# A change to a kernel

A Trainium2 kernel in Tile. Each change is traced through the code before it is run; then its result is given, and at the end why.

## The inputs

From the reference program:

~~~python
D_MODEL = 1024
BATCH = 1
SEQ = 512
DEPTH = 1
CTX_LEN = 256
GRID_W = 64
N_MIXERS = 3
CHUNK = 64
Q_BLOCK = 128
EPS = 1e-6
GDN_HEADS = 8
GDN_DK = D_MODEL // GDN_HEADS
GDN_DV = D_MODEL // GDN_HEADS
GDN_CONV = 5
GDN_IN = 2 * GDN_HEADS * GDN_DK + 2 * GDN_HEADS * GDN_DV + 4 * GDN_HEADS
MLSTM_HEADS = 8
MLSTM_DQK = D_MODEL // (2 * MLSTM_HEADS)
MLSTM_DV = D_MODEL // MLSTM_HEADS
MLSTM_IN = 2 * MLSTM_HEADS * MLSTM_DQK + 2 * MLSTM_HEADS * MLSTM_DV + 4 * MLSTM_HEADS
ATTN_HEADS = 8
ATTN_KV_HEADS = 2
ATTN_GROUP = ATTN_HEADS // ATTN_KV_HEADS
ATTN_DH = D_MODEL // ATTN_HEADS
ATTN_IN = (ATTN_HEADS + 2 * ATTN_KV_HEADS) * ATTN_DH
ROPE_THETA = 10000.0
FFN_DIM = ((8 * D_MODEL // 3 + 127) // 128) * 128
FFN_CONV = 3
F32 = jnp.float32
DEPTH_2 = 2
MEM_LEN = 256
MASK_VALUE = -1e30
TINY = 1e-30
A_HEADS = 8
A_NOPE = 64
A_ROPE = 32
A_V = 64
A_Q_RANK = 384
A_KV_RANK = 256
A_QBLOCK = 128
B_HEADS = 8
B_DK = 128
B_DV = 64
B_CHUNK = 16
C_HEADS = 8
C_KV_HEADS = 2
def setup_inputs(seed=0):
    out = dict(first_inputs(seed))
    for name, value in second_inputs(seed + 1).items():
        if name != "x":
            out[name + "_2"] = value
    return out
def setup_inputs(seed=0):
    import zlib
    import numpy as np
    out = dict(_drawn_inputs(seed))
    spreads = {}
    factors = {'c_ctx': 3.87,
     'norm1_g': 5.922,
     'norm2_g': 5.338,
     'ffn_conv_b': 8.0,
     'gdn_norm_g': 8.0,
     'a_gq_2': 8.0,
     'a_gkv_2': 8.0,
     'b_gout_2': 6.671,
     'c_sink_2': 8.0,
     'g_x_2': 8.0,
     'g_mem_2': 8.0,
     'g_ffn_2': 2.676,
     'g_final_2': 2.821}
    for name, (base, spread) in spreads.items():
        noise = np.random.default_rng([zlib.crc32(name.encode()), seed]).standard_normal(out[name].shape)
        drawn = base * np.exp(spread * noise) if base else spread * noise
        out[name] = jnp.asarray(drawn.astype(out[name].dtype))
    for name, factor in factors.items():
        out[name] = (out[name] * factor).astype(out[name].dtype)
    return out
~~~

## The kernel

This version passes the check below. Parts that the changes do not touch are left out, as marked.

~~~python
import math
from contextlib import ExitStack, contextmanager
import numpy as np
import concourse.bass as bass
import concourse.tile as tile
from concourse import mybir
F32 = mybir.dt.float32
F32R = mybir.dt.float32r
BF16 = mybir.dt.bfloat16
I32 = mybir.dt.int32
AF = mybir.ActivationFunctionType
ALU = mybir.AluOpType
AX = mybir.AxisListType
PSUM = bass.MemoryType.PSUM
DRAM = bass.MemoryType.DRAM
P = 128
D = 1024
S = 512
# ... lines 19 to 21 left out
class Prog:
    WR, WH = 3, 2
    def __init__(self, tc, ctx, ins):
        self.tc = tc
        self.nc = tc.nc
        self.ins = ins
# ... lines 28 to 45 stand in the diff
            else:
                self.sm = pool
            yield pool
            self.sm, self.sp = old
    def t(self, tag, bufs, cols=512, dtype=F32, keep=False, pool=None):
        pool = pool or (self.sp if keep else self.sm)
        return pool.tile([P, cols], dtype, tag=tag, name=self.nm(tag), bufs=bufs)
    def xt(self, dtype=F32R):
        return self.xp.tile([P, 512], dtype, tag="X", name=self.nm("X"), bufs=16)
    def small(self, shape, tag, bufs, dtype=F32, pool=None):
        return (pool or self.sm).tile(shape, dtype, tag=tag, name=self.nm(tag), bufs=bufs)
# ... lines 57 to 72 stand in the diff
        i = self.cnt.get(key, 0)
        self.cnt[key] = i + 1
# ... lines 75 to 87 left out
    def split(self, src, tag, bufs, scale=None, n=512, le="v", keep=False, pool=None):
# ... lines 89 to 99 left out
        raw = self.wp.tile([P, 1024], F32, tag="wraw", name=self.nm("wr"), bufs=self.WR)[:, :src.shape[-1]]
# ... lines 101 to 104 left out
        hi = self.wp.tile([P, 1024], F32R, tag="whi", name=self.nm("wh"), bufs=self.WH)[:, :F]
# ... lines 106 to 109 left out
    def wload(self, name, b, F):
        return self.wload_cols(name, b, 0, F)
    WHI_SEQ = "a"
    WLO_SEQ = "v"
    def mm3(self, ps, w, x, start, stop):
        nc = self.nc
        wh, wl = w
        xh, xl = x
        nc.tensor.matmul(ps, wh, xh, start=start, stop=False)
        nc.tensor.matmul(ps, wh, xl, start=False, stop=False)
        nc.tensor.matmul(ps, wl, xh, start=False, stop=stop)
    def gemm_block(self, ps, w, X, C, c0, kt, n=512, k0=0, first=True, last=True):
# ... lines 122 to 127 left out
    def strip(self, name, b, X, n=512):
        ps = self.ps()[:, :n]
        self.gemm_block(ps, self.wload(name, b, 1024), X, P, 0, 8, n=n)
        return ps
    def rows_gemm(self, name, b0, X, pst):
        nc = self.nc
        for kb in range(4):
            wh, wl = self.wload(name, b0 + kb, 1024)
            for t, ps in enumerate(pst):
                for k in range(2):
                    xh, xl = X[kb * 2 + k]
                    s, f = kb == 0 and k == 0, kb == 3 and k == 1
                    c = slice(k * 512, k * 512 + 512)
                    ts = slice(t * P, t * P + P)
                    nc.tensor.matmul(ps, xh[:, ts], wh[:, c], start=s, stop=False)
                    nc.tensor.matmul(ps, xh[:, ts], wl[:, c], start=False, stop=False)
                    nc.tensor.matmul(ps, xl[:, ts], wh[:, c], start=False, stop=f)
# ... lines 145 to 155 left out
        self.cstt = self.cst.tile([P, self.ins["cst"].shape[1]], F32, tag="cstt", name="cstt")
# ... lines 157 to 168 left out
    def rsqrt(self, src, n, y, m, t, parts=1):
        nc = self.nc
        w = src.shape[-1] // parts
        cols = [tuple(a[:, i * w:i * w + w] for a in (src, y, m, t)) for i in range(parts)]
        for s_, y_, m_, t_ in cols:
            if parts == 1:
                nc.scalar.activation(y_, s_, AF.Ln, scale=1.0 / n, bias=self.eps[:y.shape[0]])
            nc.vector.tensor_scalar(m_, s_, 1.0 / n, EPS, ALU.mult, ALU.add)
            if parts > 1:
                nc.scalar.activation(y_, m_, AF.Ln)
            nc.scalar.activation(y_, y_, AF.Exp, scale=-0.5)
        for s_, y_, m_, t_ in cols:
            nc.vector.scalar_tensor_tensor(t_, y_, -0.5, m_, ALU.mult, ALU.mult)
            nc.vector.tensor_tensor(t_, t_, y_, ALU.mult)
            nc.vector.scalar_tensor_tensor(y_, t_, 1.5, y_, ALU.add, ALU.mult)
        return y
    def rsqrt_small(self, src, n, width):
        y, m, t = (self.sp.tile([P, 16], F32, tag="rq" + c, name=self.nm("rq"), bufs=4)[:, :width] for c in "ymt")
        return self.rsqrt(src, n, y, m, t), m
    def square_add(self, acc, x, last=False, scale=1.0):
        nc = self.nc
        n = x.shape[-1]
        sq = self.t("sq", 3, keep=True)[:, :n]
        nc.scalar.activation(sq, x, AF.Square, scale=scale)
# ... lines 193 to 197 left out
        ps = self.ps("a")[:, :width]
        self.nc.tensor.matmul(ps, self.ones, acc, start=True, stop=True)
# ... lines 200 to 202 left out
        ps = self.ps("a")[:, :ntile]
# ... lines 204 to 210 left out
        nc.scalar.activation(a, a, AF.Ln, bias=self.one)
# ... lines 212 to 214 left out
def blocks(w, cols, C, kt=None):
# ... lines 216 to 233 left out
def rope_tables():
    half = 16
    inv = (np.float32(10000.0) ** (-np.arange(half, dtype=np.float32) / np.float32(half))).astype(np.float32)
# ... lines 237 to 256 left out
def second_constants():
# ... lines 258 to 264 left out
    big = np.stack([cos, sin, ssin, np.concatenate([onehot, mask, np.zeros((95, 512), np.float32)])]).astype(np.float32)
# ... lines 266 to 269 left out
    st = np.ones(512, np.float32)
# ... lines 271 to 285 left out
    order, at = [], {}
    def put(name, cols):
        at[name] = len(order) // 128
# ... lines 289 to 310 left out
def second_arrays(ins):
# ... lines 312 to 318 left out
    order, at = w2cols()
    for l in range(2):
# ... lines 321 to 335 left out
        out[f"w_out{l}"] = blocks(g["w_out"][l], np.arange(1024), 128)
        out[f"x_wq{l}"] = blocks(g["x_wq"][l], np.arange(1024), 128)
# ... lines 338 to 344 stand in the diff
        out[f"f_w2{l}"] = blocks(g["f_w2"][l], np.arange(1024), 128)
    return out
def second_vectors(v, ins):
    g = {k[:-2]: np.asarray(a) for k, a in ins.items() if k.endswith("_2")}
    for l in range(2):
        for n in ("g_mix", "a_gq", "a_gkv", "g_x", "g_mem", "g_ffn"):
            v.add(f"{n}{l}", fcols(g[n][l]))
        v.add(f"gout{l}", np.concatenate([g["b_gout"][l]] * 2).reshape(128, 1))
# ... lines 353 to 356 left out
def first_arrays(ins):
# ... lines 358 to 362 left out
    cols = []
    for h in range(8):
        for part in (1, 0, 2):
# ... lines 366 to 394 left out
    same = (i[:, None] // 64) == (i[None, :] // 64)
# ... lines 396 to 411 left out
def mem_norm(p, raw, new, tmp):
    nc = p.nc
    p.mem_rk = p.cst.tile([P, 256], F32, tag="mem_rk", name="mem_rk")
    p.mem_rc = p.cst.tile([P, 2], F32, tag="mem_rc", name="mem_rc")
    S = []
    for k in range(0, 8, 2):
        sq = new()
        nc.scalar.activation(sq, pairs(p, raw(), k), AF.Square)
        S += [sq[:, :256], sq[:, 256:]]
    ps = p.ps()
# ... lines 422 to 429 left out
    p.kd = [[p.dram([P, 512], "kd") for h in range(4)] for l in range(2)]
    p.vd = [[[p.dram([P, 512], "vd") for n in range(2)] for t in range(2)] for l in range(2)]
def mem_split(p, l, raw, new):
    X = []
    for k in range(0, 8, 2):
        r, hi, lo = pairs(p, raw(), k), new(), new()
        for i in range(2):
            c = slice(i * 256, i * 256 + 256)
            g = p.col(f"g_mem{l}")[:, k + i:k + i + 1]
            p.nc.scalar.activation(hi[:, c], r[:, c], AF.Identity, scale=g)
            p.nc.vector.scalar_tensor_tensor(lo[:, c], r[:, c], g, f32(hi[:, c]), MULT, SUB)
            X.append((hi[:, c], lo[:, c]))
    return X
def mem_keys(p, l, X, m, out):
    ps = p.strip(f"x_wk{l}", m, X, n=256)
# ... lines 445 to 456 stand in the diff
    for dst, src in ((t5, p.ins["big"][3]), (rel[0], p.ins["rel"][0]), (rel[1], p.ins["rel"][1])):
        nc.sync.dma_start(dst, src)
    def rest():
        p.relrow = []
        for h in range(8):
# ... lines 462 to 464 left out
            row = new()
# ... lines 466 to 475 left out
def lower_bounds(p):
    nc = p.nc
    d, pz, na, sp = (p.cst.tile([P, 16], F32, tag=f"lb_{n}", name=f"lb_{n}") for n in ("d", "pz", "na", "sp"))
# ... lines 479 to 482 left out
    nc.scalar.activation(sp, na, AF.Ln, bias=p.one)
# ... lines 484 to 503 left out
    def __init__(self, p, gain, keep=False):
        self.p, self.gain, self.keep = p, gain, keep
        self.acc = None
        self.pre = None
        self.X, self.x, self.xd = [], [], []
# ... lines 509 to 529 left out
        self.last = p.square_add(None, x)
# ... lines 531 to 536 left out
    def done(self, cols=False):
        p = self.p
        p.xd = self.xd
        p.X = self.X
# ... lines 541 to 550 left out
    ps = p.strip(name, b, p.X)
# ... lines 552 to 554 left out
def softmax_rows(p, src, scale, negm, den, width, pool=None):
    pr = p.t("e", 3, 512, pool=pool)[:, :width]
    p.nc.scalar.activation(pr, src, AF.Exp, bias=negm, scale=scale, accum_out=den)
# ... lines 558 to 562 left out
def side_by_side(p, ps, out, scale=None):
# ... lines 564 to 566 left out
    src = ps.rearrange("p (h c) -> p h c", c=64)
# ... lines 568 to 571 left out
        nc.scalar.activation(hi, src, AF.Identity, scale=scale)
# ... lines 573 to 576 left out
    at = G.at
# ... lines 578 to 589 left out
    z, rq = rank(at["cq"], 3, 384, "z")
# ... lines 591 to 599 left out
    ps = p.strip(w_in, at["kr"], p.X)
# ... lines 601 to 606 left out
        R = half[1 - i]
# ... lines 608 to 613 left out
        ps = p.ps()
        ts = slice(t * P, t * P + P)
# ... lines 616 to 636 left out
    for pr in range(4):
# ... lines 638 to 655 left out
        Y = p.t("x", 3, keep=True)
# ... lines 657 to 690 left out
    at = G.at
# ... lines 692 to 710 left out
        O = p.ps("o")
        Y = p.t("x", 3, keep=True)
# ... lines 713 to 767 left out
    at = G.at
    w_in = f"w_in{l}"
    hgrn_consts(p, pools)
    pst = [p.ps("a"), p.ps("a"), p.ps("b"), p.ps("b")]
# ... lines 772 to 793 left out
    mm = nc.tensor.matmul
# ... lines 795 to 805 left out
        nc.scalar.activation(a, a, AF.Ln, bias=p.one)
# ... lines 807 to 826 left out
        nc.scalar.activation(b, b, AF.Exp, scale=-1.0)
# ... lines 828 to 845 left out
        for i, src in enumerate((qd[d], kend[d])):
# ... lines 847 to 881 left out
    bc = lambda a: a.unsqueeze(1).broadcast_to([P, 4, P])
# ... lines 883 to 901 left out
    ps = p.ps("o")
# ... lines 903 to 906 left out
        mm(ps, v, ah, start=jt == 0, stop=False)
        mm(ps, v, al, start=False, stop=jt == 3)
    nc.scalar.copy(O, ps[64:])
    nc.vector.tensor_tensor(O, ps[:64], O, ADD)
def branch(p, l, G, pool, n):
    nc = p.nc
    bi = "abc".index(n)
    Y = [p.split(p.load(d, "yl", 2, pool=pool), "ys", 8, le="g", pool=pool) for d in G.y[n]]
# ... lines 915 to 929 left out
def out_proj(p, name, Y, gain, kt=8, keep=False, cols=False):
    R = Resid(p, gain, keep)
    if p.r1d is not None:
        R.pre = p.col("fnorm"), p.load(p.r1d, "z", 3, keep=True)
        p.r1d = None
    for m in range(8):
        ps = p.ps()
# ... lines 937 to 943 left out
def cross(p, l):
    nc = p.nc
    V = [[p.split(p.load(p.vd[l][t][n], "kvl", 2), "V", 8, le="g") for n in range(2)] for t in range(2)]
    Y = []
# ... lines 948 to 979 left out
def ffn(p, l):
    nc = p.nc
    U = []
    for m in range(22):
# ... lines 984 to 988 left out
        U.append(p.split(z1, "U", 44, le="g"))
    return U
def layer(p, l):
    G = Box()
# ... lines 993 to 1002 stand in the diff
        p.stage = f"br{l}"
# ... lines 1004 to 1006 left out
        with p.pool(f"win{l}"):
            p.stage = f"win{l}"
            window(p, l, G)
        with p.pool(f"M{l}"):
            p.stage = f"br{l}"
            for n in "ac":
                M = branch(p, l, G, br, n)
            p.stage = f"wo{l}"
            out_proj(p, f"w_out{l}", M, p.col(f"g_x{l}"))
    with p.pool(f"cr{l}"):
        p.stage = f"cr{l}"
        Y = cross(p, l)
        p.stage = f"xo{l}"
        out_proj(p, f"x_wo{l}", Y, p.col(f"g_ffn{l}"))
    with p.pool(f"ffn{l}"):
        p.stage = f"ffn{l}"
        U = ffn(p, l)
        p.stage = f"f2{l}"
        if l == 0:
            out_proj(p, f"f_w2{l}", U, p.col("g_mix1"), kt=22, cols=True)
        else:
            R = out_proj(p, f"f_w2{l}", U, None, kt=22, keep=True)
            final(p, R)
def final(p, R):
    nc = p.nc
    p.stage = "fin"
    for k in range(8):
        t = R.x[k]
# ... lines 1035 to 1040 stand in the diff
    def __init__(self, p, row):
        nc = p.nc
# ... lines 1043 to 1047 left out
        for i, (n, row) in enumerate((("c", row), ("c_ctx", rowc))):
            nc.vector.tensor_tensor(sc[:, :, i], p.col(n), p.sigmoid(p.col(n), a[:, 8 * i:8 * i + 8]), MULT)
            for q in range(2):
                ps = p.ps("ab"[i])
                for j in range(4):
                    dg = p.t("dg", 4, P)
                    nc.vector.tensor_scalar(dg, p.ident, sc[:, q * 4 + j, i:i + 1], None, MULT)
                    nc.tensor.matmul(ps[:, j * P:j * P + P], p.ones, dg, start=True, stop=True)
# ... lines 1056 to 1065 stand in the diff
                                                 (dst if o else p.col("b_mod"))[:, j:j + 1], MULT, ADD,
                                                 accum_out=dst[:, j:j + 1])
    def by_tensor(self):
        p, nc = self.p, self.p.nc
        ps = p.ps("o")
        for j in range(7):
            w = p.wraw(p.ins["w_mods"][j])
# ... lines 1073 to 1075 left out
        for i, dst in enumerate((p.modl, p.modc)):
            nc.vector.tensor_tensor(dst[:, 9:16], v[:, :, i], p.col("b_mod")[:, 9:16], ADD)
# ... lines 1078 to 1081 left out
def modulated(p, x, r, a, b, new, tmp, pack=1):
    nc = p.nc
    n = r.shape[-1]
    X = []
# ... lines 1086 to 1112 left out
def gates(p, H, C, gd):
    nc = p.nc
    w = p.wload("gdn_in", 24, 1024)
    pl, pc = p.ps(), p.ps()
# ... lines 1117 to 1123 left out
        src = bcx[:32, t * P:t * P + P] if t < 2 else bl[:32, (t - 2) * P:(t - 2) * P + P]
# ... lines 1125 to 1127 left out
    new = lambda n, s=sh: gd.pool.tile(s, F32, tag="gt" + n, name="gt" + n, bufs=1)
# ... lines 1129 to 1134 left out
    nc.scalar.activation(na, na, AF.Ln, bias=p.one)
# ... lines 1136 to 1141 left out
    nc.scalar.activation(na, na, AF.Ln, bias=p.one)
# ... lines 1143 to 1148 left out
    gd.beta, gd.g = beta, g
    ps = p.ps("a")
# ... lines 1151 to 1158 left out
    gd.e, gd.dl = ex[:, 0], ex[:, 1]
    gd.al = [ex[:, 2], ex[:, 3]]
    gd.rki = new("rki", [P, NT, 8])
    gd.rq = new("rq", [P, 4, 8])
    gd.rb, gd.kd = new("rb"), new("kd")
# ... lines 1164 to 1173 left out
    for src, dst, n in segs:
        nc.scalar.activation(dst, src, AF.Identity, scale=wc(2))
# ... lines 1176 to 1181 left out
    nc.scalar.activation(a, a, AF.Exp, scale=-1.0)
    nc.scalar.activation(a, a, AF.Ln, bias=p.one)
# ... lines 1184 to 1187 left out
def head_prep(p, h, H, C, gd, grp):
# ... lines 1189 to 1196 left out
        pc = p.ps()
# ... lines 1198 to 1200 left out
        sq = p.t("cs", 3, L0 + 512)[:, :n]
# ... lines 1202 to 1209 left out
    ps = p.ps("a")
# ... lines 1211 to 1224 left out
    for d in range(2):
        G = p.t("G", 2, 384)
        nc.gpsimd.tensor_tensor(six(G), gd.g[:, :, d, h:h + 1].broadcast_to([P, NT, 64]),
                                gd.c("gge" if d else "gle").unsqueeze(1).broadcast_to([P, NT, 64]), MULT)
        ps = p.ps("a")[:, :384]
        nc.tensor.matmul(ps, gd.c("lt" if d else "gt"), G, start=True, stop=False)
        nc.tensor.matmul(six(ps), gd.identb, gd.negm[d].unsqueeze(1).broadcast_to([P, NT, 64]), start=False, stop=True)
# ... lines 1232 to 1245 left out
    qk = p.ps("a")
# ... lines 1247 to 1257 left out
    def tiles(ps, o, src, t0, n):
        for t in range(n):
            nc.tensor.transpose(ps[:, o + t * P:o + t * P + P], src[:, tcol(t0 + t):tcol(t0 + t) + P], p.ident)
# ... lines 1261 to 1266 left out
    ps, kt = p.ps("b"), p.t("kv", 3)
# ... lines 1268 to 1270 left out
    ps, vt = p.ps("b"), p.t("kv", 3)
# ... lines 1272 to 1274 left out
    ps, kv = p.ps("b"), p.t("kv", 3)
# ... lines 1276 to 1285 left out
    g.dk, g.dv = p.dram([NT, P, 2, P], "dk"), p.dram([NT, P, 2, P], "dv")
    g.dq, g.dQK = p.dram([P, 2, 512], "dq"), p.dram([P, 2, 4, 2, 64], "dQK")
# ... lines 1288 to 1291 left out
def inverses(p, grp):
# ... lines 1293 to 1296 left out
    sq = lambda a: a.rearrange("p (j i) -> p j i", j=32)
    X, nb = (p.t(f"i{c}", 1, 1024, pool=pool) for c in "xn")
    nc.gpsimd.memset(nb[32:64], 0.0)
    for d in range(2):
        nc.sync.dma_start(X[rows[d]], grp.dN[d].rearrange("h t q j i -> (h t q) (j i)"))
    nc.scalar.mul(nb[rows[0]], X[rows[0]], -1.0)
    nc.scalar.mul(sq(nb)[rows[1]], sq(X)[rows[1]].rearrange("p j i -> p i j"), -1.0)
    nc.gpsimd.memset(X[:n], 0.0)
    nc.gpsimd.memset(X[:n, ::33], 1.0)
    nv, xv = sq(nb)[:n], sq(X)[:n]
    for k in range(31, 0, -1):
        t = p.t("it", 1, 384, pool=pool)[:n, :k * (32 - k)].rearrange("p (j c) -> p j c", j=k)
# ... lines 1309 to 1315 stand in the diff
    nc.scalar.copy(sq(tr)[rows[1]], sq(X)[rows[1]].rearrange("p j i -> p i j"))
    for d in range(2):
        R_, T_ = (X, tr) if d == 0 else (tr, X)
        nc.sync.dma_start(grp.dR[d][0].rearrange("h t q j i -> (h t q) (j i)"), R_[rows[d]])
        nc.sync.dma_start(grp.dR[d][1].rearrange("h t q j i -> (h t q) (j i)"), T_[rows[d]])
        first = 0 if d == 0 else 1
        for h in range(2):
            nc.gpsimd.memset(grp.R[d][h], 0.0)
            for q in range(4):
                qs = slice(q * 32, q * 32 + 32)
# ... lines 1326 to 1338 stand in the diff
    for d in range(2):
        for c in range(2):
            rb, ra = c * 64 + (d == 1) * 32, c * 64 + (d == 0) * 32
# ... lines 1342 to 1348 stand in the diff
    h0 = grp.i * 2
    v3 = lambda a: a.rearrange("p (h c) -> p h c", h=2)
    hc = lambda h: slice(h * P, h * P + P)
# ... lines 1352 to 1365 stand in the diff
        for h in range(2):
# ... lines 1367 to 1373 stand in the diff
            nc.scalar.copy(s.wq[:, :, c, half(c)], pw[:, :, c])
        if t >= 2:
# ... lines 1376 to 1390 stand in the diff
                mm(ps[half(c), hc(h)], s.wq[:, h, c, half(c)], S0[:, hc(h)], start=True, stop=True)
            else:
                mm(ps[:, hc(h)], s.wq[:, h, c], S0[:, hc(h)], start=True, stop=True)
# ... lines 1394 to 1415 stand in the diff
            else:
                for h in range(2):
                    nc.scalar.activation(Sa[:, hc(h)], S0[:, hc(h)], AF.Identity,
                                         scale=gd.al[c][:, s.t, s.d, h0 + h:h0 + h + 1])
            nc.vector.tensor_tensor(S1, Sa, ps, ADD)
        S[s.d] = S1
# ... lines 1422 to 1450 stand in the diff
        gd.od[t, grp.i] = d
    nxt = [prepare(0, d) for d in range(2)]
    for step in range(NT):
        cur = nxt
        if step + 1 < NT:
            nxt = [prepare(step + 1, d) for d in range(2)]
        for i in range(2):
# ... lines 1458 to 1466 stand in the diff
    c1 = gd.pool.tile([P, n], F32, tag="c1", name="c1")
    nc.sync.dma_start(c1, p.ins["cst1"])
    gd.c = lambda name: c1[:, p.cst1_off[name][0]:sum(p.cst1_off[name])]
    gd.identb = gd.pool.tile([P, P], BF16, tag="identb", name="identb")
    nc.vector.tensor_copy(gd.identb, p.ident)
    gd.hsel, gd.negm = [], []
    for c in range(2):
# ... lines 1474 to 1476 left out
        gd.hsel.append(t)
    for m in ("negf", "negb"):
        t = gd.pool.tile([P, 64], BF16, tag=m, name=m)
        nc.vector.tensor_copy(t, gd.c(m))
        gd.negm.append(t)
def others(p, gd, H, mod, newc, z, pool):
    nc = p.nc
    todo = []
    Z = Box()
    def gate(m):
        t = z("z")
        nc.scalar.copy(t, p.strip("gdn_gate", m, H))
        a = p.sigmoid(t, z("z2"))
        nc.gpsimd.tensor_tensor(t, t, a, MULT)
# ... lines 1491 to 1517 stand in the diff
    nc = p.nc
    gd = Box()
    gd.od, gd.gate = {}, []
# ... lines 1521 to 1527 stand in the diff
            xc = []
            for k in range(4):
                t = p.t("xc", 4)
                nc.sync.dma_start(t.rearrange("p (k n) -> p k n", k=2),
                                  p.ins["ctxT"][2 * k:2 * k + 2].rearrange("k p n -> p k n"))
                xc += [t[:, :256], t[:, 256:]]
            mod.by_tensor()
            for j in range(9):
                mod.column(j, 1024)
            p.stage = "h"
            mh = lambda: p.t("mh", 4)
            rl = norm_rows(p, xl)
            rc = norm_rows(p, xc)
            H = modulated(p, xl, rl, scales(p, p.col("norm1_g"), p.modl, 0), p.modl[:, 0:8], p.xt, mh)
# ... lines 1542 to 1553 stand in the diff
                    p.stage = f"prep{h}"
# ... lines 1555 to 1562 stand in the diff
                    while todo and spent < upto:
                        cost, f = todo.pop(0)
                        stage, p.stage = p.stage, "fill"
# ... lines 1566 to 1598 stand in the diff
    p.xd = []
    g = scales(p, p.col("norm2_g"), p.modl, 24)
    for m in range(8):
        t = new()
        nc.sync.dma_start(t, p.ins["xT"][m])
        ps = p.strip("gdn_out", m, Y)
        nc.vector.scalar_tensor_tensor(t, ps, p.modl[:, 16 + m:17 + m], t, MULT, ADD)
        x.append(t)
        s = sq()
        nc.scalar.activation(s, t, AF.Square)
        d = p.dram([P, 512], "xd")
        nc.sync.dma_start(d, t)
        p.xd.append(d)
        if m == 7:
            nc.vector.tensor_scalar(t, t, g[:, m:m + 1], None, MULT)
            break
        nc.scalar.activation(t, t, AF.Identity, scale=g[:, m:m + 1])
        if acc is not None:
            nc.gpsimd.tensor_tensor(s, acc, s, ADD)
        acc = s
    ps = p.ps("a")
# ... lines 1620 to 1626 stand in the diff
    xdo = p.xd
    with p.pool("glu"):
        p.stage = "glu"
        U = []
        for m in range(22):
# ... lines 1632 to 1635 left out
            nc.scalar.activation(t, pg, AF.Identity, scale=wc(1), bias=p.col("fconvb")[:, m:m + 1])
            nc.vector.scalar_tensor_tensor(t[:, 1:], pg[:, :511], wc(0), t[:, 1:], MULT, ADD)
            nc.vector.scalar_tensor_tensor(t[:, :511], pg[:, 1:], wc(2), t[:, :511], MULT, ADD)
# ... lines 1639 to 1642 left out
        p.stage = "gl2"
# ... lines 1644 to 1647 left out
        p.xd, p.X = [], []
# ... lines 1649 to 1662 left out
        p.stage = "fin1"
        p.r, p.rc, p.r1d = rstd_twice(p, a1, a2)
def rstd_twice(p, a1, a2):
    nc = p.nc
    ps1, ps2, pc = p.ps(), p.ps(), p.ps("o")
# ... lines 1668 to 1672 left out
    def both(s1, s2, new):
# ... lines 1674 to 1680 left out
    r1, r = both(ps1, ps2, lambda c: p.t("z", 3, keep=True) if c == "v" else
# ... lines 1682 to 1684 left out
    rc = both(pc[:, :4], pc[:, 4:8], lambda c: p.sp.tile([P, 16], F32, tag="rq" + c, name=p.nm("rq"), bufs=4)[:, :4])[1]
    return r, rc, d
def body(tc, names, aps, out, offs):
    with ExitStack() as ctx:
        p = Prog(tc, ctx, dict(zip(names, aps)))
# ... lines 1690 to 1697 stand in the diff
            for l in range(2):
                layer(p, l)
def arrays_of(inputs):
    ins = {k: np.asarray(v) for k, v in inputs.items()}
    v = Pack()
    first_vectors(v, ins)
    second_vectors(v, ins)
    c, c1 = constants(), first_constants()
    c2, big = second_constants()
    tr = lambda a: np.ascontiguousarray(a[0].T).reshape(8, 128, -1)
    arrays = {"xT": tr(ins["x"]), "ctxT": tr(ins["ctx"]), "memT": tr(ins["mem_2"]), "vec": v.array(),
# ... lines 1709 to 1725 left out
~~~

## The check

Each version is built for the chip and then run in the instruction-level simulator with its race detector on. The run must end, and the outputs must be finite and agree with the reference within bounds. A version can fail by a data race, a semaphore race, a deadlock, NaN or inf, wrong values, a read of memory that it has not written, or a refusal by the build. The simulator fills memory that was never written with NaN and refuses most reads of bytes that still belong to an earlier tile. Tile gives a tile its slot at its first write; tiles of one tag take their slots in the order in which the code first writes them, while other ready work may be reordered; a deadlock over slots is found when the kernel is built.

## Change 1, to the kernel above

~~~diff
--- before.py
+++ after.py
@@ -28,18 +28,21 @@
         self.n = 0
         self.stage = "S"
         self.cnt = {}
-        self.cst = ctx.enter_context(tc.tile_pool(name="cst", bufs=1))
-        self.wp = ctx.enter_context(tc.tile_pool(name="wp", bufs=2))
+        self.cst = ctx.enter_context(self.tiles("cst"))
+        self.wp = ctx.enter_context(self.tiles("wp"))
         self.dr = ctx.enter_context(tc.tile_pool(name="dr", bufs=1, space=DRAM))
-        self.xp = ctx.enter_context(tc.tile_pool(name="xp", bufs=1))
+        self.xp = ctx.enter_context(self.tiles("xp"))
         self.sm = self.sp = None
         self.kc = {}
+        self.psb = {}
     def nm(self, s):
         self.n += 1
         return f"{self.stage}_{s}_{self.n}"
+    def tiles(self, name, **kw):
+        return self.tc.tile_pool(name=name, bufs=1, reuse_waits="tile", **kw)
     @contextmanager
-    def pool(self, name, keep=False):
-        with self.tc.tile_pool(name=name, bufs=1) as pool:
+    def pool(self, name, keep=False, **kw):
+        with self.tiles(name, **kw) as pool:
             old = self.sm, self.sp
             if keep:
                 self.sp = pool
@@ -57,16 +60,18 @@
     @contextmanager
     def banks(self, **bufs):
         with ExitStack() as st:
-            self.psb = {t: (st.enter_context(self.tc.tile_pool(name="ps" + t, bufs=1, space=PSUM)), n)
-                        for t, n in bufs.items()}
+            old = self.psb
+            self.psb = {**old, **{t: (st.enter_context(self.tiles("ps" + t, space=PSUM)), n)
+                                  for t, n in bufs.items()}}
             yield
+            self.psb = old
     def ps(self, tag="g"):
         pool, n = self.psb[tag]
         return pool.tile([P, 512], F32, tag=tag, name=self.nm("ps" + tag), bufs=n)
     def dram(self, shape, tag):
         return self.dr.tile(shape, F32, name=self.nm(tag))
-    def load(self, src, tag, bufs, cols=512, keep=False, pool=None):
-        t = self.t(tag, bufs, cols, keep=keep, pool=pool)
+    def load(self, src, tag, bufs, cols=512, keep=False, pool=None, n=None):
+        t = self.t(tag, bufs, cols, keep=keep, pool=pool)[:, :n]
         self.nc.sync.dma_start(t, src)
         return t
     def pick(self, key, seq):
@@ -338,7 +343,7 @@
         out[f"x_wk{l}"] = blocks(g["x_wkv"][l], np.arange(1024), 128)
         wv = g["x_wkv"][l][:, 1024:]
         out[f"x_wv{l}"] = np.ascontiguousarray(
-            wv.reshape(4, 2, 128, 2, 512).transpose(3, 0, 2, 1, 4).reshape(8, 128, 1024))
+            wv.reshape(2, 4, 128, 4, 256).transpose(3, 0, 2, 1, 4).reshape(8, 128, 1024))
         out[f"x_wo{l}"] = blocks(g["x_wo"][l], np.arange(1024), 128)
         ff = np.stack([blocks(g["f_w1"][l], np.arange(2816), 128), blocks(g["f_w3"][l], np.arange(2816), 128)], 1)
         out[f"f_w13{l}"] = np.ascontiguousarray(ff.reshape(44, 128, 1024))
@@ -445,12 +450,18 @@
     p.nc.vector.tensor_tensor(out, ps, p.mem_rk, MULT)
     p.nc.sync.dma_start(p.kd[l][m // 2][:, (m % 2) * 256:(m % 2) * 256 + 256], out)
 def mem_values(p, l, X, n, out):
-    pst = [p.ps() for _ in range(2)]
-    p.rows_gemm(f"x_wv{l}", n * 4, X, pst)
+    nc = p.nc
+    ps = p.ps()
+    w = [p.wload(f"x_wv{l}", n * 2 + kb, 1024) for kb in range(2)]
     for t in range(2):
-        f = out()
-        p.nc.scalar.activation(f, pst[t], AF.Identity, scale=p.mem_rc[:, t:t + 1])
-        p.nc.sync.dma_start(p.vd[l][t][n], f)
+        ts = slice(t * P, t * P + P)
+        for k in range(8):
+            c = slice(k % 4 * 256, k % 4 * 256 + 256)
+            p.mm3(ps[:, t * 256:t * 256 + 256], [x[:, ts] for x in X[k]], [x[:, c] for x in w[k // 4]], k == 0, k == 7)
+    for t in range(2):
+        o = slice(t * 256, t * 256 + 256)
+        nc.scalar.activation(out[:, o], ps[:, o], AF.Identity, scale=p.mem_rc[:, t:t + 1])
+        nc.sync.dma_start(p.vd[l][t][n // 2][:, (n % 2) * 256:(n % 2) * 256 + 256], out[:, o])
 def window_bias(p, new):
     nc = p.nc
     t5, rel = new(), [new(), new()]
@@ -993,10 +1004,10 @@
     G.at = w2cols()[1]
     G.y = {"a": [], "b": [], "c": []}
     G.acc = [None] * 8
-    with p.pool(f"he{l}") as even, p.pool(f"hg{l}") as odd, p.tc.tile_pool(name=f"ht{l}", bufs=1) as tail:
+    with p.pool(f"he{l}") as even, p.pool(f"hg{l}") as odd, p.tiles(f"ht{l}") as tail:
         p.stage = f"hg{l}"
         hgrn(p, l, G, (even, odd), tail)
-    with p.pool(f"ml{l}") as low, p.pool(f"mm{l}") as mid, p.pool(f"mla{l}"), p.tc.tile_pool(name=f"me{l}", bufs=1) as high:
+    with p.pool(f"ml{l}") as low, p.pool(f"mm{l}") as mid, p.pool(f"mla{l}"), p.tiles(f"me{l}") as high:
         p.stage = f"mla{l}"
         mla(p, l, G, low, mid, high)
     with p.pool(f"br{l}") as br, p.pool(f"acc{l}") as G.pool:
@@ -1035,6 +1046,8 @@
         (nc.gpsimd if k % 3 == 2 else nc.vector).tensor_tensor(t, t, p.r, MULT)
         nc.sync.dma_start(p.out[k * P:(k + 1) * P, :], t)
 MULT, ADD, SUB, MAX, MIN = ALU.mult, ALU.add, ALU.subtract, ALU.max, ALU.min
+SCP = 60
+GS, MORE, RB, F0, F1 = [[0], [1], [2, 3]], 2, 8, 32, 4.6
 NT = 6
 L0 = 258
 class Modulation:
@@ -1056,10 +1069,10 @@
                 nc.scalar.copy(row[:, q * 512:q * 512 + 512], ps)
         p.modl = p.cst.tile([P, 48], F32, tag="modl", name="modl")
         p.modc = p.cst.tile([P, 16], F32, tag="modc", name="modc")
-    def column(self, j, n, pool=None):
+    def column(self, j, n, pool=None, tag="wm", bufs=4):
         p = self.p
         for o in range(0, 1024, n):
-            t = p.load(p.ins["w_mod"][j][:, o:o + n], "wm", 4 if j < 16 else 2, n, pool=pool)
+            t = p.load(p.ins["w_mod"][j][:, o:o + n], tag, bufs, n, pool=pool)
             for i, dst in enumerate((p.modl, p.modc) if j < 16 else (p.modl,)):
                 out = t if i == 1 or j >= 16 else p.t("wmj", 1, n)
                 p.nc.vector.tensor_tensor_reduce(out, t, self.rows[i][:, o:o + n], 1.0,
@@ -1309,7 +1322,7 @@
         nc.gpsimd.tensor_tensor(t, nv[:, :k, k:k + 1].broadcast_to([n, k, 32 - k]),
                                 xv[:, k:k + 1, k:].broadcast_to([n, k, 32 - k]), MULT)
         nc.gpsimd.tensor_tensor(xv[:, :k, k:], xv[:, :k, k:], t, ADD)
-    grp.R = [[pool.tile([P, NT * P], F32, tag="R", name=p.nm("R"), bufs=12).rearrange("p (t i) -> p t i", t=NT) for h in range(2)] for d in range(2)]
+    grp.R = [[pool.tile([P, NT * P], F32, tag="R", name=p.nm("R"), bufs=RB).rearrange("p (t i) -> p t i", t=NT) for h in range(2)] for d in range(2)]
     TB = pool.tile([P, 2, NT, 32], F32, tag="TB", name=p.nm("TB"), bufs=1)
     tr = nb
     nc.scalar.copy(sq(tr)[rows[0]], sq(X)[rows[0]].rearrange("p j i -> p i j"))
@@ -1326,13 +1339,14 @@
                 nc.sync.dma_start(grp.R[d][h][qs, :, qs], grp.dR[d][0][h, :, q].rearrange("t j i -> j t i"))
                 if q % 2 == first:
                     nc.sync.dma_start(TB[qs, h], grp.dR[d][1][h, :, q].rearrange("t j i -> j t i"))
-    px, pr = p.ps("a"), p.ps("b")
+    px = p.ps("i")
     x = p.t("it", 1, 384, pool=pool)
     each = [(d, h, t, c, c * 64 + (d == 1) * 32, c * 64 + (d == 0) * 32, (h * NT + t) * 32)
             for d in range(2) for h in range(2) for t in range(NT) for c in range(2)]
     for d, h, t, c, rb, ra, o in each:
         nc.tensor.matmul(px[ra:ra + 32, o:o + 32], grp.NB[rb:rb + 32, h, t], TB[rb:rb + 32, h, t], start=True, stop=True)
     nc.scalar.copy(x, px[:, :384])
+    pr = p.ps("i")
     for d, h, t, c, rb, ra, o in each:
         nc.tensor.matmul(pr[rb:rb + 32, o:o + 32], x[ra:ra + 32, o:o + 32], grp.R[d][h][ra:ra + 32, t, ra:ra + 32],
                          start=True, stop=True)
@@ -1342,7 +1356,7 @@
             for h in range(2):
                 nc.scalar.mul(grp.R[d][h][rb:rb + 32, :, ra:ra + 32],
                               pr[rb:rb + 32, h * 192:h * 192 + 192].rearrange("p (t i) -> p t i", t=NT), -1.0)
-def scan(p, grp, gd, pool, fill):
+def scan(p, grp, gd, pool, banks, more):
     nc = p.nc
     mm = nc.tensor.matmul
     new = lambda tag, bufs, cols=256: p.t(tag, bufs, cols, pool=pool)
@@ -1352,14 +1366,16 @@
     half = lambda c: slice(c * 64, c * 64 + 64)
     O, done = {}, {}
     S = [None, None]
+    if grp.i == 3:
+        wide = p.t("ix", 1, 1024, pool=grp.pool)
     def prepare(step, d):
         s = Box()
         s.d, s.step = d, step
         s.t = t = step if d == 0 else (1 - step if step < 2 else 7 - step)
         s.bc = lambda a: a[:, t, d, h0:h0 + 2].unsqueeze(2).broadcast_to([P, 2, P])
-        k4 = p.load(grp.dk[t].rearrange("p h c -> p (h c)"), "k4", 3, 256, pool=pool)
-        v4 = p.load(grp.dv[t].rearrange("p h c -> p (h c)"), "v4", 3, 256, pool=pool)
-        ke, s.kd = new("ke", 2), new("kd", 4)
+        k4 = p.load(grp.dk[t].rearrange("p h c -> p (h c)"), "k4", 3 + (more > 0), 256, pool=pool)
+        v4 = p.load(grp.dv[t].rearrange("p h c -> p (h c)"), "v4", 3 + (more > 0), 256, pool=pool)
+        ke, s.kd = new("ke", 2), new("kd", 4 + more)
         nc.gpsimd.tensor_tensor(v3(ke), v3(k4), s.bc(gd.e), MULT)
         nc.gpsimd.tensor_tensor(v3(s.kd), v3(k4), s.bc(gd.kd), MULT)
         ps = p.ps()
@@ -1367,7 +1383,7 @@
             R = grp.R[d][h][:, t]
             mm(ps[:, hc(h)], R, v4[:, hc(h)], start=True, stop=True)
             mm(ps[:, 256 + h * P:384 + h * P], ke[:, hc(h)], R, start=True, stop=True)
-        s.u, s.wq = new("u", 4), new("wq", 4, 512).rearrange("p (h c i) -> p h c i", h=2, c=2)
+        s.u, s.wq = new("u", 4 + more), new("wq", 4 + more, 512).rearrange("p (h c i) -> p h c i", h=2, c=2)
         nc.scalar.copy(s.u, ps[:, :256])
         pw = ps[:, 256:].rearrange("p (h c i) -> p h c i", h=2, c=2)
         for c in range(2):
@@ -1376,15 +1392,15 @@
             for c in range(2):
                 o = (t - 2) * P + c * 64
                 nc.sync.dma_start(s.wq[:, :, c, half(1 - c)], grp.dq[:, :, o:o + 64])
-            s.qk = p.load(grp.dQK[:, d, t - 2].rearrange("p h i -> p (h i)"), "sQK", 4, 128, pool=pool)
+            s.qk = p.load(grp.dQK[:, d, t - 2].rearrange("p h i -> p (h i)"), "sQK", 4 + more, 128, pool=pool)
         return s
     def first(s, c):
         S0 = S[s.d]
-        s.y = new("y", 4) if c == (0 if s.d == 0 else 1) else s.y
+        s.y = new("y", 4 + more) if c == (0 if s.d == 0 else 1) else s.y
         if S0 is None:
             nc.vector.tensor_copy(s.y[half(c)], s.u[half(c)])
             return
-        s.pc = p.ps("cd"[s.d])
+        s.pc = p.ps(banks[s.d])
         ps = s.pc[:, :256]
         for h in range(2):
             if s.t < 2:
@@ -1394,22 +1410,22 @@
         nc.vector.tensor_tensor(s.y[half(c)], s.u[half(c)], ps[half(c)], SUB)
         if s.t >= 2:
             if c == (0 if s.d == 0 else 1):
-                s.tmp = new("tmp", 4)
+                s.tmp = new("tmp", 4 + more)
             nc.vector.tensor_tensor(v3(s.tmp)[half(c)], v3(ps[half(1 - c)]), s.bc(gd.e)[half(c)], MULT)
     def second(s, c):
         S0 = S[s.d]
         if s.step == NT - 1 and c == (1 if s.d == 0 else 0):
             return
         if S0 is None:
-            s.pc = p.ps("cd"[s.d])
+            s.pc = p.ps(banks[s.d])
         ps = s.pc[:, 256:]
         for h in range(2):
             mm(ps[:, hc(h)], s.kd[half(c), hc(h)], s.y[half(c), hc(h)], start=True, stop=True)
-        S1 = new(f"S{s.d}", 2)
+        S1 = new(f"S{s.d}{grp.i % 2}", 2)
         if S0 is None:
             nc.scalar.copy(S1, ps)
         else:
-            Sa = new("Sa", 2)
+            Sa = new("Sa", 2 + more // 2)
             if grp.i >= 2:
                 a = gd.al[c][:, s.t, s.d, h0:h0 + 2]
                 nc.gpsimd.tensor_tensor(v3(Sa), v3(S0), a.unsqueeze(2).broadcast_to([P, 2, P]), MULT)
@@ -1422,29 +1438,30 @@
     def output(s):
         if s.t < 2:
             return
-        ps = p.ps("g" if grp.i == 3 and s.step == NT - 1 else "o")
+        ps = p.ps("g" if grp.i >= 2 and s.step == NT - 1 else "o")
         for h in range(2):
             for c in range(2):
                 mm(ps[half(c), hc(h)], s.qk[half(c), h * 64:h * 64 + 64], s.y[half(c), hc(h)], start=True, stop=True)
         if s.t not in O:
-            O[s.t] = new("O", 5)
+            O[s.t] = wide[:, (s.t - 2) * 256:(s.t - 1) * 256] if grp.i == 3 else new("O", 5)
             nc.vector.tensor_tensor(O[s.t], s.tmp, ps[:, :256], ADD)
         else:
             o = O[s.t]
-            nc.vector.tensor_tensor(s.tmp, s.tmp, ps[:, :256], ADD)
             nc.gpsimd.tensor_tensor(o, o, s.tmp, ADD)
-            finish(s.t - 2, o)
-    def finish(t, o):
-        bc = lambda a: a.unsqueeze(2).broadcast_to([P, 2, P])
-        nc.gpsimd.tensor_tensor(v3(o), v3(o), bc(gd.rq[:, t, h0:h0 + 2]), MULT)
+            nc.vector.tensor_tensor(o, o, ps[:, :256], ADD)
+            finish(s.t - 2, o, s.step == NT - 1 and grp.i >= 2)
+    def finish(t, o, last):
+        rq = gd.rq[:, t, h0:h0 + 2]
         ss = p.small([P, 2], "oss", 2, pool=pool)
         sq = new("osq", 1)
         for h in range(2):
-            nc.scalar.activation(sq[:, hc(h)], o[:, hc(h)], AF.Square, accum_out=ss[:, h:h + 1])
+            nc.scalar.activation(sq[:, hc(h)], o[:, hc(h)], AF.Square, scale=rq[:, h:h + 1], accum_out=ss[:, h:h + 1])
         r, _ = p.rsqrt_small(ss, P, 2)
-        nc.gpsimd.tensor_tensor(v3(o), v3(o), bc(r), MULT)
-        if grp.i == 3:
-            gd.od[t, 3] = o
+        nc.vector.tensor_tensor(r, r, rq, MULT)
+        e = nc.vector if last else nc.gpsimd
+        e.tensor_tensor(v3(o), v3(o), r.unsqueeze(2).broadcast_to([P, 2, P]), MULT)
+        if grp.i >= 2:
+            gd.od[t, grp.i] = o
             return
         d = p.dram([P, 256], "od")
         nc.sync.dma_start(d, o)
@@ -1458,9 +1475,10 @@
             for f in (first, second):
                 for s in cur:
                     f(s, i if s.d == 0 else 1 - i)
+                yield
         for s in cur:
             output(s)
-        fill(step)
+        yield
 def gdn_consts(p, gd):
     nc = p.nc
     n = p.ins["cst1"].shape[1]
@@ -1491,27 +1509,28 @@
         d = p.dram([P, 512], "gate")
         nc.sync.dma_start(d, t)
         gd.gate.append(d)
-        mod.column(16 + m, 512, pool)
+        mod.column(16 + m, 512, pool, "C", 8)
     def norm():
         mem_norm(p, newc, lambda: p.xt(F32), lambda n: z("z2")[:, :n])
     def split(l):
         Z.X = mem_split(p, l, newc, p.xt)
     def keys(l, m):
-        mem_keys(p, l, Z.X, m, z("z")[:, :256])
-        mod.column(24 + l * 12 + m, 512, pool)
+        t = z("z")
+        mem_keys(p, l, Z.X, m, t[:, :256])
+        mod.column(24 + l * 12 + m, 512, pool, "C", 8)
     def values(l, n):
-        mem_values(p, l, Z.X, n, lambda: z("z"))
-        for j in range(2):
-            mod.column(32 + l * 12 + n * 2 + j, 512, pool)
+        t = z("z")
+        mem_values(p, l, Z.X, n, t)
+        mod.column(32 + l * 12 + n, 512, pool, "C", 8)
     for m in range(8):
         todo.append((5.1, lambda m=m: gate(m)))
     todo.append((5, norm))
     for l in range(2):
         todo.append((0, lambda l=l: split(l)))
-        for m in range(8):
-            todo.append((2.6, lambda l=l, m=m: keys(l, m)))
-        for n in range(2):
-            todo.append((10.2, lambda l=l, n=n: values(l, n)))
+        for i in range(8):
+            todo.append((2.6, lambda l=l, i=i: keys(l, i)))
+            if i % 2 == 1:
+                todo.append((5.1, lambda l=l, i=i: values(l, i // 2)))
     todo.append((0, lambda: lower_bounds(p)))
     return todo
 def gdn(p):
@@ -1521,7 +1540,7 @@
     with p.pool("GA", keep=True) as ga, p.tc.tile_pool(name="C", bufs=1) as cp:
         gd.pool = ga
         newc = lambda dtype=F32: cp.tile([P, 512], dtype, tag="C", name=p.nm("C"), bufs=8)
-        with p.pool("stk", keep=True), p.pool("st"), p.banks(g=3, a=2, b=2, o=1):
+        with p.pool("stk", keep=True), p.pool("st"), p.banks(a=2, b=2, o=1):
             p.stage = "mod"
             mod = Modulation(p, ga.tile([P, 1024], F32, tag="rowl", name="rowl"))
             xl = [p.load(p.ins["xT"][k], "xl", 8) for k in range(8)]
@@ -1542,12 +1561,12 @@
             C = modulated(p, xc, rc, scales(p, p.col("norm1_g"), p.modc, 0), p.modc[:, 0:8], lambda: newc(F32R), mh,
                           pack=2)
             gdn_consts(p, gd)
-        with p.tc.tile_pool(name="iv", bufs=1) as iv:
+        with p.tc.tile_pool(name="iv", bufs=1) as iv, p.banks(i=1):
             grps = [new_group(p, gi, iv) for gi in range(4)]
             def inv(g):
                 p.stage = f"inv{g}"
                 inverses(p, grps[g])
-            with p.pool("prep"), p.banks(g=3, a=3, b=2):
+            with p.pool("prep"), p.banks(a=2, b=2):
                 p.stage = "gat"
                 gates(p, H, C, gd)
                 for h in range(8):
@@ -1555,8 +1574,8 @@
                     head_prep(p, h, H, C, gd, grps[h // 2])
                     if h in (3, 5):
                         inv(h // 2 - 1)
-            with p.pool("scan") as sp, p.banks(g=3, o=1, c=1, d=1, a=1, b=1):
-                todo = others(p, gd, H, mod, newc, lambda n: p.t(n, 2, pool=iv), sp)
+            with p.pool("scan") as sp, p.banks(o=1, c=1, d=1, a=1):
+                todo = others(p, gd, H, mod, newc, lambda n: p.t(n, 2, pool=iv), cp)
                 spent = 0
                 def fill(upto):
                     nonlocal spent
@@ -1566,33 +1585,49 @@
                         f()
                         p.stage = stage
                         spent += cost
-                def heads_out(gi):
+                def heads_out(gi, gates):
                     o = [gd.od[t, gi] for t in range(4)]
-                    if gi < 3:
-                        o = [p.load(d, "ol", 4, 256, pool=sp) for d in o]
+                    if gi < 2:
+                        o = [newc()[:, :256] for d in o]
+                        for t, d in zip(o, [gd.od[t, gi] for t in range(4)]):
+                            nc.sync.dma_start(t, d)
                     for h in range(2):
-                        g = p.load(gd.gate[gi * 2 + h], "z", 2, pool=iv)
-                        ps = p.ps("ab"[h])
+                        g = gates(gi * 2 + h)
+                        ps = p.ps()
                         for t in range(4):
                             nc.tensor.transpose(ps[:, t * P:t * P + P], o[t][:, h * P:h * P + P], p.ident)
                         nc.vector.scalar_tensor_tensor(g, ps, p.col("gnorm"), g, MULT, MULT)
                         Y.append(p.split(g, "X", 16, pool=p.xp))
                 Y = []
-                fill(20)
-                for g in range(4):
-                    p.stage = f"scan{g}"
-                    scan(p, grps[g], gd, sp, lambda step: fill(20 + (g * NT + step + 1) * 5.6))
-                    if g < 2:
-                        inv(g + 2)
-                    if g == 2:
-                        todo += [(1.7, lambda i=i: heads_out(i)) for i in range(3)]
+                fill(F0)
+                steps = 0
+                for gs in GS:
+                    run = [scan(p, grps[g], gd, sp, ("cd", "ai")[i], MORE) for i, g in enumerate(gs)]
+                    for part in range(NT * 5):
+                        for g, f in zip(gs, run):
+                            p.stage = f"scan{g}"
+                            with p.tc.high_priority(SCP):
+                                next(f)
+                        if part % 5 == 4:
+                            steps += len(gs)
+                            fill(F0 + steps * F1)
+                    for g in gs:
+                        if g < 2:
+                            inv(g + 2)
+                            todo.append((1.7, lambda g=g: heads_out(g, lambda h: p.load(gd.gate[h], "z", 2, pool=iv))))
+                p.stage = "gout"
+                both = p.t("in", 1, 1024, pool=iv)
+                last = [both[:, :512], both[:, 512:], *(p.t("z2", 2, pool=iv) for h in range(2))]
+                for h in range(4):
+                    nc.sync.dma_start(last[h], gd.gate[4 + h])
                 fill(1000)
-                p.stage = "gout"
                 bias = window_bias(p, newc)
-                heads_out(3)
-                new = lambda: iv.tile([P, NT * P], F32, tag="R", name=p.nm("R"), bufs=12)[:, :512]
-                return gdn_out(p, Y, new, lambda: p.t("z2", 2, pool=iv), lambda: p.t("wq", 4, pool=sp), bias)
-def gdn_out(p, Y, new, sq, tmp, fill):
+                for g in (2, 3):
+                    heads_out(g, lambda h: last[h - 4])
+                new = lambda: iv.tile([P, NT * P], F32, tag="R", name=p.nm("R"), bufs=RB)[:, :512]
+                big = [p.t(n, 1, 1024, pool=iv) for n in ("ix", "in")]
+                return gdn_out(p, Y, new, (big[0][:, :512], big[0][:, 512:], big[1][:, :512]), lambda: p.t("z2", 2, pool=iv), lambda: p.t("wq", 4 + MORE, pool=sp), bias)
+def gdn_out(p, Y, new, three, sq, tmp, fill):
     nc = p.nc
     p.stage = "gout"
     x, acc = [], None
@@ -1620,7 +1655,7 @@
     nc.tensor.matmul(ps, p.ones, acc, start=True, stop=False)
     nc.tensor.matmul(ps, p.ones, s, start=False, stop=True)
     fill()
-    r = p.rsqrt(ps, D, new(), new(), new(), 2)
+    r = p.rsqrt(ps, D, *three, 2)
     return modulated(p, x, r, None, p.modl[:, 24:32], p.xt, tmp)
 def conv_glu(p, X):
     nc = p.nc
@@ -1690,8 +1725,9 @@
         p.out = out
         p.vec_off, p.cst_off, p.cst1_off, p.cst2_off = offs
         p.load_consts()
+        ctx.enter_context(p.banks(g=3))
         H = gdn(p)
-        with p.pool("P2", keep=True), p.banks(o=1, a=2, b=2, g=3):
+        with p.pool("P2", keep=True), p.banks(o=1, a=2, b=2):
             p.stage = "set"
             layer_consts(p)
             conv_glu(p, H)
~~~

### Trace

**Step 1. Inventory, in diff order.**
- `tiles` wraps `tile_pool(..., reuse_waits="tile")` for SBUF and PSUM pools; `banks` merges over the outer dict; `load` gains `n`.
- `x_wv` blocks are re-laid as 8 blocks of 256 columns × 4 k-tiles.
- `mem_values` uses one "g" bank and one output tile.
- Tail and high pools go through `tiles`.
- New constants `GS, MORE, RB, F0, F1, SCP`; `column` takes tag and bufs.
- `inverses`: R from 12 to `RB` = 8 slots; px and pr share bank tag "i".
- `scan` becomes a generator: more slots, bank letters passed in, group 3's O in "ix", `finish` algebra changed.
- `others`: columns on tag "C"; four `values` per layer.
- `gdn`: bank sets, groups 2 and 3 interleaved, `heads_out` and the late buffers changed.
- `body`: g=3 opened once.

**Step 2. PSUM count.** The first stage has g3+a2+b2+o1 = 8. Prep has g3+i1+a2+b2 = 8. Scan has g3+i1+o1+c1+d1+a1 = 8. P2 has g3+o1+a2+b2 = 8. Each fits in 8 banks. `self.psb = old` after each `yield` restores the outer names. In scan the name "b" is gone; the printed scan users are `p.ps()`, `"o"`, `banks[s.d]`, `p.ps("i")` in `inverses`, and `p.ps("a")` in `gdn_out`. The bodies of `lower_bounds` and `rest` are partly left out.

**Step 3. Do px and pr deadlock on one "i" slot?** `nc.scalar.copy(x, px[:, :384])` is the last read of px and precedes `pr = p.ps("i")`. px rows: d=0 fills 32–63 and 96–127, d=1 fills 0–31 and 64–95, columns up to 384. The copy reads only written bytes, and pr gets the slot afterwards. Closed.

**Step 4. `a` shrinks from 3 to 2 in prep.** The printed users are one tile in `gates`, then per head one tile, one per d, and qk. Their last reads are in left-out lines, so three simultaneously live tiles are not shown.

**Step 5. Value layout.** `reshape(2, 4, 128, 4, 256).transpose(3, 0, 2, 1, 4)` gives [n, kb, p, k4, col]. Block n*2+kb holds rows (kb*4+k4)*128+p. For k=5 the code takes `w[1]`, columns 256–511: k4=1, rows from 640. That matches `X[5]`. n=3 goes to `vd[l][t][1]`, columns 256–511, feature 768. Correct. Each `mm3` gives xh·wh + xh·wl + xl·wh.

**Step 6. Two accumulation groups in one bank.** t=0 uses columns 0–255 for k=0..7, then t=1 starts on 256–511. A start clears the whole bank's written-bits on the quadrants its output touches, as the Trainium skill's PSUM page says, but not data. The question is whether t=1, k=0 could overtake t=0, k=4, which needs `w[1]`. Both t write one tile and one bank, and two TensorE accesses of a bank keep queue order. t=0 is complete before the clear, and both activations come after. `WH` = 2 covers exactly the two weights held.

**Step 7. `others` indices.** Gates cover 16–23. Keys cover 24–31 and 36–43. `32 + l * 12 + n`, n=0..3, covers 32–35 and 44–47. All 48 columns of `modl` are written (0–15 earlier: j<9 in the first stage, 9–15 by tensor). C-tag loads are transient, in 8 slots of 512 columns.

**Step 8. Fill budget against the z2 slots.** `last` takes both z2 slots before `fill(1000)`. Would a remaining gate or norm then wait for ever? Total cost: 8·5.1+5 = 45.8; per layer 8·2.6+4·5.1 = 41.2, twice 82.4; two `heads_out` 3.4. Sum 131.6. The last in-scan fill is 32+24·4.6 = 142.4, so the list is already empty. `gd.gate[4..7]` were also written long before.

**Step 9. Generator length.** Each step has four yields in the loop and one after output: 5·6 = 30, equal to `NT * 5`. The 30th `next` stops at the final yield, after the last `output`, so no StopIteration arises.

**Step 10. Slots with groups 2 and 3 interleaved.** kd, u, wq and sQK have 6 slots. At part 0 group 2 prepares steps 0 and 1 (4 tiles) and group 3 four more, 8 in all. Tile 7 (group 3, step 1, d=0) waits for group 2's step 0. u and wq free in `first` at i=1, kd in `second` at i=1. Does group 2 need anything written behind tile 7? It uses banks c and d, y (4 live of 6), and S00/S10. None sits behind it. Group 3's step 0 holds slots 5 and 6 and also runs.

In mid run (step 2), group 3's step-3 sQK tiles wait for group 2's `output`, which takes "o", tmp (4 live of 6) and O. Whatever g banks blocked prepares hold, `output` uses g only at step 5, when no prepare follows. Sa has 3 slots, released at each S1. No cycle.

**Step 11. O storage.** `wide` slices are (t-2)*256 for t=2..5, 1024 columns in all, each written by the first branch before reads. "ix" comes free after inv(3), which runs after scan 1. Group 2's four O tiles fit in 5; groups 0 and 1 still go through DRAM.

**Step 12. `finish` algebra.** Previously o·rq was squared, then multiplied by r. Now `scale=rq[:, h:h + 1]` squares rq·o, and o is multiplied by r·rq. Equal in mathematics. The new vector add has one PSUM input; GpSimd touches only SBUF.

**Step 13. R, X and the late buffers.** R: inv(0) and inv(1) fill 8; inv(2) reuses scan 0's after it, inv(3) scan 1's. `gdn_out` takes 8 tiles for x, exactly 8, because rsqrt's three come from "ix" and "in". Those wait for `heads_out(3)` and `heads_out(2)`, both earlier in code. `last[h - 4]` maps heads 4–7 correctly. Y is appended in head order, 16 X tiles, after both memory splits are consumed.

**Step 14. Space.** Added in scan: k4/v4 2048, kd 2048, u 2048, wq 4096, sQK 1024, y 2048, tmp 2048, S 4096, Sa 1024 = 20480 bytes. Removed: wm 4096, ol 4096, R 4·3072 = 12288, also 20480. Net zero in that stage.

**Step 15. Weighing.** The riskiest new access is the interleaved scan on 6 slots, closed by group 2 needing nothing queued behind group 3's prepares. The z2 hold is closed by 131.6 < 142.4. What remains is unprinted: `reuse_waits`, `high_priority`, and the left-out "a" readers. No printed line leads to a failure, so the forecast is a pass.

Verdict before the run: it passes the check (chance of passing: 81 in 100).

### Result

The version passed the check.

## Why change 1 passed

A near version deadlocked:

~~~text
DeadlockException: Deadlock detected!
Tile glu_wh_2040_9019 (needed by I-9021, InstActivation from kernel.py::84) is waiting for a slot of tag 'whi' of pool 'wp' (bufs=2); all of that tag's slots are held by glu_wh_2028_8941, glu_wh_2032_8972.
Tile glu_wr_2055_9126 (needed by I-9127, InstDMACopy from kernel.py::106) is waiting for a slot of tag 'wraw' of pool 'wp' (bufs=3); all of that tag's slots are held by glu_wr_2039_9017, glu_wr_2043_9048, glu_wr_2051_9095.
[cut]
~~~

From that version to this one (the hunks that bear on the fault; 8 others are left out):

~~~diff
--- before.py
+++ after.py
@@ -1041,5 +1047,6 @@
         nc.sync.dma_start(p.out[k * P:(k + 1) * P, :], t)
 MULT, ADD, SUB, MAX, MIN = ALU.mult, ALU.add, ALU.subtract, ALU.max, ALU.min
-GS, MORE, RB, F0, F1 = [[0], [1], [2, 3]], 2, 8, 20, 5.6
+SCP = 60
+GS, MORE, RB, F0, F1 = [[0], [1], [2, 3]], 2, 8, 32, 4.6
 NT = 6
 L0 = 258
@@ -1605,13 +1615,18 @@
                         if g < 2:
                             inv(g + 2)
-                            todo.append((1.7, lambda g=g: heads_out(g)))
+                            todo.append((1.7, lambda g=g: heads_out(g, lambda h: p.load(gd.gate[h], "z", 2, pool=iv))))
+                p.stage = "gout"
+                both = p.t("in", 1, 1024, pool=iv)
+                last = [both[:, :512], both[:, 512:], *(p.t("z2", 2, pool=iv) for h in range(2))]
+                for h in range(4):
+                    nc.sync.dma_start(last[h], gd.gate[4 + h])
                 fill(1000)
-                p.stage = "gout"
                 bias = window_bias(p, newc)
-                heads_out(2)
-                heads_out(3)
+                for g in (2, 3):
+                    heads_out(g, lambda h: last[h - 4])
                 new = lambda: iv.tile([P, NT * P], F32, tag="R", name=p.nm("R"), bufs=RB)[:, :512]
-                return gdn_out(p, Y, new, lambda: p.t("z2", 2, pool=iv), lambda: p.t("wq", 4 + MORE, pool=sp), bias)
-def gdn_out(p, Y, new, sq, tmp, fill):
+                big = [p.t(n, 1, 1024, pool=iv) for n in ("ix", "in")]
+                return gdn_out(p, Y, new, (big[0][:, :512], big[0][:, 512:], big[1][:, :512]), lambda: p.t("z2", 2, pool=iv), lambda: p.t("wq", 4 + MORE, pool=sp), bias)
+def gdn_out(p, Y, new, three, sq, tmp, fill):
     nc = p.nc
     p.stage = "gout"
@@ -1641,5 +1656,5 @@
     nc.tensor.matmul(ps, p.ones, s, start=False, stop=True)
     fill()
-    r = p.rsqrt(ps, D, new(), new(), new(), 2)
+    r = p.rsqrt(ps, D, *three, 2)
     return modulated(p, x, r, None, p.modl[:, 24:32], p.xt, tmp)
 def conv_glu(p, X):
~~~

The easiest place to break was tag "R" in `gdn_out`. The eight `t = new()` tiles in `x` fill all `RB` = 8 slots, and `modulated(p, x, r, ...)` reads them only once `r` exists. The near version took `r`'s scratch from the same tag: `p.rsqrt(ps, D, new(), new(), new(), 2)`. That is 8 + 3 = 11 tiles in 8 slots. The ninth waits for an `x` tile whose last reader needs `r`, so the wait is circular. The kernel before the change had 12 slots, so 11 fitted.

This version passes `*three`: two halves of "ix" and one of "in", each 512 of 1024 columns. "ix" comes free after `heads_out` of group 3, whose O tiles lie in `wide`; "in" after `heads_out` of group 2. Neither waits for `r`.

The message names only "whi" and "wraw" tiles of the glu stage and is cut. They are likely the downstream end: glu weight tiles stay held because their matmuls need the X that `modulated` never produces. The rule, from the code and the message: a tile needed to release a full tag must not be drawn from that tag. Tile finds this while building, so nothing reaches a chip.

The trace in hindsight. Step 13 decided it: x takes "exactly 8, because rsqrt's three come from "ix" and "in"". Step 15 did not carry this forward and named the interleaved scan as riskiest, though the near version already had that interleaving. Recounted and right: 131.6 against 142.4, 30 yields, 20480 bytes both ways, 48 `modl` columns, 8 banks in each stage. Step 4 rested on left-out lines; step 15 left `reuse_waits` and `high_priority` open. The pass settles these for the build and simulator: two "a" banks suffice in prep and both arguments are accepted. It settles nothing about a chip.

To carry over. When a tag's slot count is cut, count every tile taken from it up to the first release, including scratch for a value that the releasing reads need. The printed part of a cut deadlock message may name only later weight tiles queued behind that cycle.
